# A change to a kernel

A Trainium2 kernel in Tile. Each change is traced through the code before it is run; then its result is given, and at the end why.

## The inputs

From the reference program:

~~~python
D_MODEL = 1024
BATCH = 1
SEQ = 256
DEPTH = 2
GRID_W = 64
CTX_LEN = 256
HEAD_DIM = 64
Q_BLOCK = 128
ROPE_THETA = 10000.0
EPS = 1e-6
N_EVEN = (DEPTH + 1) // 2
N_ODD = DEPTH // 2
A_WIDTH = D_MODEL // 2
A_GROUPS = A_WIDTH // HEAD_DIM
CHUNK = 128
B_HEADS = D_MODEL // (4 * HEAD_DIM)
B_WIDTH = B_HEADS * 2 * HEAD_DIM
E_SPLITS = (A_WIDTH, 2 * A_WIDTH, 2 * A_WIDTH + B_WIDTH, 2 * A_WIDTH + 2 * B_WIDTH)
E_IN = 2 * A_WIDTH + 3 * B_WIDTH
C_HEADS = (D_MODEL // 2) // HEAD_DIM
C_KV_HEADS = 2
C_GROUP = C_HEADS // C_KV_HEADS
C_WIDTH = C_HEADS * HEAD_DIM
C_KV_WIDTH = C_KV_HEADS * HEAD_DIM
D_WIDTH = D_MODEL // 2
D_BLOCKS = D_WIDTH // HEAD_DIM
CONV_W = 4
LRU_C = 8.0
O_SPLITS = (C_WIDTH, C_WIDTH + C_KV_WIDTH, C_WIDTH + 2 * C_KV_WIDTH, C_WIDTH + 2 * C_KV_WIDTH + D_WIDTH)
O_IN = C_WIDTH + 2 * C_KV_WIDTH + 2 * D_WIDTH
FFN_DIM = 2816
N_EXPERTS = 8
TOP_K = 2
kernel_name = 'hybrid_diffusion_gmlp_diffattn_gqa_rglru_moe'
~~~

The reference program's inputs, by name, type and shape:

~~~text
x: float32 [1, 256, 1024]
c: float32 [1, 1024]
ctx: float32 [1, 256, 1024]
c_ctx: float32 [1024]
w_mod: float32 [2, 1024, 6144]
b_mod: float32 [2, 6144]
norm_mix_g: float32 [2, 1024]
norm_ffn_g: float32 [2, 1024]
w_out: float32 [2, 1024, 1024]
e_w_in: float32 [1, 1024, 2560]
a_norm_g: float32 [1, 512]
a_ws: float32 [1, 8, 128, 128]
a_bs: float32 [1, 8, 128]
b_qnorm_g: float32 [1, 64]
b_knorm_g: float32 [1, 64]
b_lq1: float32 [1, 64]
b_lk1: float32 [1, 64]
b_lq2: float32 [1, 64]
b_lk2: float32 [1, 64]
b_subln_g: float32 [1, 128]
ffn_w1: float32 [1, 1024, 2816]
ffn_w3: float32 [1, 1024, 2816]
ffn_w2: float32 [1, 2816, 1024]
o_w_in: float32 [1, 1024, 1792]
c_qnorm_g: float32 [1, 64]
c_knorm_g: float32 [1, 64]
d_conv_w: float32 [1, 4, 512]
d_conv_b: float32 [1, 512]
d_wa: float32 [1, 2, 8, 64, 64]
d_ba: float32 [1, 2, 512]
d_wx: float32 [1, 2, 8, 64, 64]
d_bx: float32 [1, 2, 512]
d_lambda: float32 [1, 2, 512]
router_w: float32 [1, 1024, 8]
router_b: float32 [1, 8]
moe_w1: float32 [1, 8, 1024, 2816]
moe_w3: float32 [1, 8, 1024, 2816]
moe_w2: float32 [1, 8, 2816, 1024]
~~~

## The kernel

This version passes the check below. Parts that the changes do not touch are left out, as marked.

~~~python
import math
from collections import deque
from contextlib import ExitStack, nullcontext
import numpy as np
import concourse.bacc as bacc
import concourse.bass as bass
import concourse.tile as tile
from concourse import mybir
from concourse.bass_utils import run_bass_kernel_spmd
F32 = mybir.dt.float32
F32R = mybir.dt.float32r
I32 = mybir.dt.int32
# ... lines 13 to 15 left out
PSUM = bass.MemoryType.PSUM
SP = mybir.EngineType.SP
D = 1024
T = 256
FF = 2816
NE = 8
EPS = 1e-6
GRID_W = 64
LAM_INIT = 0.8 - 0.6 * math.exp(0.0)
C_ID, C_TRI, C_IOTA, C_IOTA2, C_COS, C_SIN, C_Z, C_Z1, C_LOW, C_E, C_CAP = 0, 128, 256, 384, 512, 640, 768, 832, 896, 960, 968
C_N = 976
GROUPS = (1, 5, 3, 3, 3, 2, 2, 2)
CAPS = tuple(32 * g for g in GROUPS)
BUNDLES = (
    (((0, 0),) * 4,),
    (tuple((1, g) for g in range(4)), ((1, 4), (2, 0), (2, 1), (2, 2))),
    (((5, 0), (5, 1), (6, 0), (6, 1)),),
# ... lines 33 to 41 stand in the diff
    c[:, C_ID:C_ID + 128] = np.eye(128)
    c[:, C_TRI:C_TRI + 128] = np.triu(np.ones((128, 128)), 1)
    c[:, C_IOTA:C_IOTA + 128] = np.arange(128)
    c[:, C_IOTA2:C_IOTA2 + 128] = np.arange(128) % 32
    half = 16
    freqs = np.float32(10000.0) ** (-np.arange(half, dtype=np.float32) / np.float32(half))
    t = np.arange(T)
    cos = np.zeros((T, 64), np.float32)
    sin = np.zeros((T, 64), np.float32)
    for a, pos in enumerate((t // GRID_W, t % GRID_W)):
# ... lines 52 to 69 left out
def layout(inputs):
    a = {n: np.ascontiguousarray(np.asarray(v)) for n, v in inputs.items()}
    wr = a["router_w"][0].reshape(8, 128, NE).transpose(1, 0, 2).reshape(128, 64)
    vec = np.concatenate([a[n].reshape(-1, 128).T for n, _ in SMALL] + [wr], axis=1)
# ... lines 74 to 77 left out
    gone = [n for n, _ in SMALL if n != "norm_ffn_g"] + ["router_w"]
    return {**{n: v for n, v in a.items() if n not in gone}, "vec": np.ascontiguousarray(vec), "brow": brow, "cst": shape_constants()}
FILL = dict(
    k0=((0, 6),), v0=((0, 8),), va0=((0, 7),), ua0=((0, 9), (0, 4), (0, 5)), out0=(),
# ... lines 82 to 85 left out
class Net:
    def __init__(self, tc, I, out):
        self.tc, self.nc, self.I, self.out = tc, tc.nc, I, out
# ... lines 89 to 91 left out
        self.ring = deque()
        self.eidx = None
        self.share = self.after = None
        self.tasks = []
        self.plan, self.pos = [], 0
    def spawn(self, gen, delay=0):
        task = [delay, gen]
        self.tasks.append(task)
        if delay <= 0:
            self.advance(task)
# ... lines 102 to 106 left out
    def pump(self, n=1):
        for _ in range(n):
# ... lines 109 to 112 left out
    def drain(self):
        while self.tasks:
            self.pump()
    def pool(self, name, bufs=1, **k):
        return self.tc.tile_pool(name=name, bufs=bufs, reuse_waits="tile", **k)
    def ps(self, name="ps"):
        return self.pp.tile([128, 512], F32, tag="ps", name=name)
    def row(self, name="row", dt=F32):
        return self.rp.tile([128, 512], dt, tag="row", name=name)
    def split(self, hi, lo, src):
        a = self.nc.scalar.activation(hi, src, AF.Copy)
        return a.ins, self.nc.vector.tensor_tensor(lo, src, hi, op=ALU.subtract).ins
    def extra_weights(self, pool, raw, split, last=None):
        if pool is None:
            self.ring = deque(x for x in self.ring if x[0] is self.wp)
            self.xw = None
        else:
            self.ring.extendleft([(pool, "raw", raw)] * raw)
            self.xw = (pool, raw, split)
        self.xend = 1 << 30 if last is None else 1 + max(i for i, w in enumerate(self.plan) if w["key"] == last)
    def wtile(self, kind, dt):
        if kind == "raw":
            pool, tag, bufs = self.ring[0]
            self.ring.rotate(-1)
            return pool.tile([128, 2048], dt, tag=tag, name="raw", bufs=bufs)
        more = 0 if self.xw is None else self.xw[2]
        i = self.cnt[kind] = self.cnt.get(kind, -1) + 1
        own = i % (2 + more) < 2
        return (self.wp if own else self.xw[0]).tile([128, 2048], dt, tag=kind, name=kind, bufs=2 if own else more)
    def plan_w(self, key, src, shape, split=True, late=False):
        parts = src if isinstance(src, list) else [(0, 128, src)]
        self.plan.append(dict(key=key, parts=parts, shape=shape, split=split, late=late, raw=None, hl=None))
    def ahead(self, raws=None, splits=None):
        more = self.xw or (None, 0, 0)
        raws = len(self.ring) if raws is None else raws
        splits = 1 + more[2] if splits is None else splits
        end = self.pos + raws if self.xw is None else min(self.pos + raws, self.xend)
        for w in self.plan[self.pos:end]:
            if w["late"] and self.eidx is None:
                break
            if w["raw"] is None:
                a, b = w["shape"]
                w["raw"] = self.wtile("raw", F32)[:, 0:a * b].rearrange("p (a b) -> p a b", a=a)
                for p0, p1, src in w["parts"]:
                    self.load = self.nc.sync.dma_start(w["raw"][p0:p1], src() if callable(src) else src)
            if w["split"] and splits > 0:
                splits -= 1
                if w["hl"] is None:
                    a, b = w["shape"]
                    hi, lo = (self.wtile(k, F32R)[:, 0:a * b].rearrange("p (a b) -> p a b", a=a) for k in ("whi", "wlo"))
                    nc, raw = self.nc, w["raw"]
                    nc.scalar.activation(hi, raw, AF.Copy)
                    n = 0 if self.share is None else int(self.share * b) // 32 * 32
                    nc.vector.tensor_tensor(lo[:, :, n:], raw[:, :, n:], hi[:, :, n:], op=ALU.subtract)
                    if n:
                        nc.gpsimd.tensor_tensor(lo[:, :, :n], raw[:, :, :n], hi[:, :, :n], op=ALU.subtract)
                    w["hl"] = (hi, lo)
    def W(self, key):
        w = self.plan[self.pos]
        assert w["key"] == key, (w["key"], key)
        self.ahead(None, 1 if w["split"] else 0)
        self.pos += 1
        self.last = w["raw"]
        return w["hl"] if w["split"] else w["raw"]
    def mm3(self, o, lh, ll, rh, rl, start, stop):
        mm = self.nc.tensor.matmul
        mm(o, lh, rh, start=start, stop=False)
        mm(o, lh, rl, start=False, stop=False)
        mm(o, ll, rh, start=False, stop=stop)
    def powm(self, out, ss, n):
        g = self.nc.gpsimd
        g.tensor_scalar(out, ss, 1.0 / n, EPS, op0=ALU.mult, op1=ALU.add)
        g.tensor_tensor(out, out, self.mhalf[:, 0:out.shape[-1]] if len(out.shape) == 2 else self.mhalf, op=ALU.pow)
    def setup(self):
        nc, I, es = self.nc, self.I, self.es
# ... lines 188 to 190 left out
        self.ring.extend([(self.wp, "raw", 3)] * 3)
        self.mp = es.enter_context(self.pool("small", bufs=2))
        self.dp = es.enter_context(self.pool("dram", space=bass.MemoryType.DRAM))
        self.pp = es.enter_context(self.pool("psum", bufs=8, space=PSUM))
        cp = self.cp
        vec = cp.tile([128, I["vec"].shape[1]], F32, name="vec")
        nc.sync.dma_start(vec, I["vec"])
        self.ahead(2, 0)
# ... lines 199 to 201 left out
        self.ident = cst[:, C_ID:C_ID + 128]
        X = self.xp.tile([128, 4, D], F32, name="X")
        self.X = X
        for b in range(4):
            nc.sync.dma_start(X[:, b], I["ctx" if b > 1 else "x"][0, (b % 2) * 128:(b % 2 + 1) * 128])
# ... lines 207 to 212 left out
        self.rows = ExitStack()
        self.rp = self.rows.enter_context(self.pool("rows", bufs=11, side="right"))
        self.hs = ExitStack()
# ... lines 216 to 271 left out
        nc, I, cp, cst = self.nc, self.I, self.cp, self.cst
# ... lines 273 to 304 left out
    def mod_chunk(self, l, ci, delay=1):
        nc, I = self.nc, self.I
        s, half = ci // 2, ci % 2
        ps = self.ps("pmod")
        for h in range(2):
            raw = self.W(("mod", l, ci, h))
            for k in range(4):
                nc.tensor.matmul(ps[k * 32:k * 32 + 32], self.cv[:, h * 4 + k], raw[:, k], start=h == 0, stop=h == 1,
                                 tile_position=(0, 32 * k))
# ... lines 314 to 343 left out
    def mod_vec(self, p, l, ci, delay):
        v = self.nc.vector
        s, half = ci // 2, ci % 2
        acc = [p.tile([128, 512], F32, tag="macc", name="macc", bufs=4) for _ in range(1 if l == 1 and s > 1 else 2)]
# ... lines 348 to 403 left out
    def rms(self, b, scratch):
        nc = self.nc
        ss = self.mp.tile([128, 2], F32, tag="ss", name="ss", bufs=8)
# ... lines 407 to 416 left out
    def norm_T(self, l, which, b, xn, k4):
        nc = self.nc
        ks = slice(k4 * 4, k4 * 4 + 4)
# ... lines 420 to 424 left out
        pt = self.ps("ptn")
# ... lines 426 to 438 left out
    def norm_block(self, l, which, b, ready=None):
# ... lines 440 to 446 left out
    def until(self, cond):
        while not cond():
            self.pump()
# ... lines 450 to 453 left out
    def rows_half(self, key, h, ps, blocks, n, w=None):
        nk = 2048 // n
        hi, lo = self.W((key, h)) if w is None else w
        for k in range(nk):
            kk = h * nk + k
            for i, b in enumerate(blocks):
                bs = slice(b * 128, (b + 1) * 128)
# ... lines 461 to 466 left out
        ps = [self.ps() for _ in blocks]
# ... lines 468 to 470 left out
    def rows_pairs(self, key, done):
        w = [self.W((key, 0)), self.W((key, 1))]
        for p in range(2):
            ps = [self.ps() for _ in range(2)]
            for kk in range(8):
                hi, lo = w[kk // 4]
                for i in range(2):
                    bs = slice((p * 2 + i) * 128, (p * 2 + i + 1) * 128)
# ... lines 479 to 484 left out
    def head_norm_rope(self, ps, nh, tabs, b, perm=False):
# ... lines 486 to 488 left out
        ss = self.mp.tile([128, 8], F32, tag="hss", name="hss", bufs=4)[:, 0:nh]
# ... lines 490 to 492 left out
        nc.vector.tensor_reduce(ss, v3(t1), axis=AX.X, op=ALU.add)
        self.powm(rs, ss, 64)
        if perm:
            src = ps.rearrange("p (n g d) -> p n g d", n=2, d=64)
            dst = qn.rearrange("p (g n d) -> p n g d", n=2, d=64)
# ... lines 498 to 517 left out
        nc.scalar.activation(out, ps, AF.Copy, scale=0.5)
# ... lines 519 to 524 left out
        self.nc.vector.tensor_tensor(lo, ps, hi, op=ALU.subtract)
# ... lines 526 to 530 left out
    def out_proj(self, l, y_tile, yT, blocks, halves, gates, done):
        nc = self.nc
        order = [h * 4 + k for h in halves for k in range(4)]
# ... lines 534 to 539 left out
        def mm(kk, b, ps, w):
            bs = slice(b * 128, (b + 1) * 128)
            self.mm3(ps, yT[0][:, kk, bs], yT[1][:, kk, bs], w[0][:, kk % 4], w[1][:, kk % 4], kk == order[0], kk == order[-1])
        y_tile(order[0])
        y_tile(order[1])
        ps = [self.ps() for _ in blocks]
# ... lines 546 to 575 left out
    def attend0(self, b, h, po, qT, kT, v, yb):
# ... lines 577 to 579 left out
        Ps, ss = [], []
        for c in range(2):
# ... lines 582 to 584 left out
            P = self.row("P")
# ... lines 586 to 594 left out
        pt = self.ps("pt")
        for kb in range(nk // 128):
            nc.tensor.transpose(pt[:, kb * 128:(kb + 1) * 128], Ps[0][:, kb * 128:(kb + 1) * 128], self.ident)
        PT = self.row("PT")
# ... lines 599 to 612 left out
        nc.vector.tensor_tensor(v3(yb), v3(po), r4.unsqueeze(2).broadcast_to([128, 4, 128]), op=ALU.mult)
        nc.gpsimd.tensor_tensor(v3(yb), v3(yb), self.sub.unsqueeze(1).broadcast_to([128, 4, 128]), op=ALU.mult)
    def startup(self, mp):
        nc = self.nc
        X4 = range(4)
        with self.pool("start") as p:
# ... lines 619 to 621 left out
            def turn(b, xn):
                for k4 in range(2):
# ... lines 624 to 626 left out
                    dst = xT[:, k4 * 4:k4 * 4 + 4, b * 128:(b + 1) * 128]
# ... lines 628 to 632 left out
            def modulate(k4):
                ks = slice(k4 * 4, k4 * 4 + 4)
# ... lines 635 to 638 left out
                for k in range(k4 * 4, k4 * 4 + 4):
# ... lines 640 to 643 left out
                    last = self.split(self.hT[0][:, k], self.hT[1][:, k], t)
# ... lines 645 to 658 left out
            last = modulate(0)
# ... lines 660 to 663 left out
            last = modulate(1)
# ... lines 665 to 669 left out
    def layer0_mixer(self):
        nc, I = self.nc, self.I
# ... lines 672 to 675 left out
        ps = self.startup(p)
        with self.pool("mix0b") as p:
# ... lines 678 to 683 left out
            ready = set()
# ... lines 685 to 705 left out
            def attention():
                while len(ready) < 8:
                    yield 1
                for b in X4:
                    po = self.ps("po")
# ... lines 711 to 714 left out
            gated = set()
            def va_block(b, ps):
# ... lines 717 to 719 left out
                ss = self.mp.tile([128, 1], F32, tag="ss", name="ss", bufs=8)
# ... lines 721 to 738 left out
            def gmlp():
                while len(gated) < 8:
                    yield 1
                for g2 in range(4):
                    pm = self.ps("pm")
                    for i in range(2):
                        g = g2 * 2 + i
                        gs = slice(g * 64, (g + 1) * 64)
                        o = pm[:, i * 256:(i + 1) * 256].rearrange("p (b d) -> p b d", b=4)
                        nc.tensor.matmul(o, wsT[:, g], vg[:, :, gs], start=True, stop=True)
                        bs = self.col[:, self.o_a_bs + g:self.o_a_bs + g + 1]
# ... lines 750 to 769 left out
    def plan_ffn(self):
        I = self.I
        last = FF // 256 - 1
# ... lines 773 to 783 left out
    def ffn0(self):
        nc = self.nc
        with self.pool("ffn") as p, self.pool("ffnw") as wx:
            Y = p.tile([128, 4, D], F32, name="Y")
            self.extra_weights(wx, 2, 0, ("ffn_w2", FF // 256 - 1))
            last = FF // 256 - 1
            def hidden(c):
# ... lines 791 to 794 left out
                po = {(f, m): self.ps("ph") for f in range(2) for m in range(2)} if c == 0 else {}
# ... lines 796 to 818 left out
            def down(cs, gs):
                ws = [self.W(("ffn_w2", c)) for c in cs]
                steps = [(g, w, f) for g, w in zip(gs, ws) for f in range(2)]
                for b2 in range(2):
                    py = {(b, n): self.ps("py") for b in (0, 1) for n in (0, 1)}
                    for i, ((gh, gl), w, f) in enumerate(steps):
                        for b in range(2):
                            bs = slice((b2 * 2 + b) * 128, (b2 * 2 + b + 1) * 128)
# ... lines 827 to 861 left out
        for m, dst in enumerate((rs, ivs)):
# ... lines 863 to 905 left out
    def attend1(self, b, g, po, S, qT, kT, v, yr):
        nc = self.nc
        Ps = []
        for n in range(2):
# ... lines 910 to 912 left out
            P = self.row("P")
# ... lines 914 to 917 left out
        for n in range(2):
            pt = self.ps("pt")
            for kb in range(4):
                nc.tensor.transpose(pt[:, kb * 128:(kb + 1) * 128], Ps[n][:, kb * 128:(kb + 1) * 128], self.ident)
            PT = self.row("PT")
# ... lines 923 to 945 left out
    def layer1_mixer(self, p, yr):
        nc, I = self.nc, self.I
# ... lines 948 to 952 left out
        ready = self.ready
        with ExitStack() as es:
# ... lines 955 to 967 left out
            As = (xd, self.X[:, 2:4].rearrange("p b (h n) -> p (b h) n", n=512))
            self.until(lambda: {0, 1} <= ready)
            def q_block(b, ps):
# ... lines 971 to 973 left out
                for g in range(4):
                    nc.tensor.transpose(pt[:, g * 128:(g + 1) * 128], o[:, g * 128:(g + 1) * 128], self.ident)
                nc.scalar.activation(qT[:, :, b * 128:(b + 1) * 128], pt.rearrange("p (g t) -> p g t", g=4), AF.Copy)
                ready.add(("q", b))
            def q_proj():
                ps = self.rows_proj("q", range(2), 512)
                for b in range(2):
                    self.spawn(q_block(b, ps[b]), 2 * b)
            def kv_block(b, ps):
                nc.scalar.activation(v[:, b], ps[:, 128:256], AF.Copy)
# ... lines 984 to 986 left out
                nc.tensor.transpose(pt[:, 0:128], o, self.ident)
                nc.vector.tensor_copy(kT[:, b * 128:(b + 1) * 128], pt[:, 0:128])
                ready.add(("k", b))
            def kv_proj():
                hi, lo = self.W(("kv", 0))
                for pair in range(2):
                    self.until(lambda: {2 * pair, 2 * pair + 1} <= ready)
                    ps = [self.ps() for _ in range(2)]
                    for k in range(8):
                        for i in range(2):
                            bs = slice((pair * 2 + i) * 128, (pair * 2 + i + 1) * 128)
                            self.mm3(ps[i][:, 0:256], self.hT[0][:, k, bs], self.hT[1][:, k, bs], hi[:, k], lo[:, k], k == 0, k == 7)
                        if k % 2 == 1:
                            self.pump()
                        if k == 3 and pair == 0:
                            self.ahead()
                    for i in range(2):
                        self.spawn(kv_block(pair * 2 + i, ps[i]), 2 * i)
            def attention():
                while not all((n, b) in ready for n in "qk" for b in range(2 if n == "q" else 4)):
                    yield 1
                for b in range(2):
                    po = self.ps("po")
                    S = self.mp.tile([128, 8], F32, tag="ssum8", name="ssum8", bufs=2)
                    for g in range(4):
                        self.spawn(self.attend1(b, g, po, S, qT, kT, v, yr))
# ... lines 1013 to 1020 left out
            def xr_proj():
                for c in range(2):
                    hi, lo = self.W(("xr", c))
                    for f in range(2):
# ... lines 1025 to 1027 left out
                        for k in range(8):
# ... lines 1029 to 1031 left out
                            if k == 3 and f == 0:
                                self.ahead()
                        conv(t, ps)
                        self.spawn(self.lru_tile(t, bd, xd, rs, ivs, As), 5)
                        if t == 2:
                            self.spawn(attention())
            def gate_tile(t, ps):
                yield from self.gelu(gate[:, t], ps)
                ready.add(("gate", t))
            def gate_proj():
                for c in range(2):
                    hi, lo = self.W(("g", c))
                    for f in range(2):
                        cs = slice(f * 128, (f + 1) * 128)
                        ps = self.ps()
                        for k in range(8):
# ... lines 1048 to 1050 left out
                            if k == 3 and f == 0:
                                self.ahead()
                        self.spawn(gate_tile(c * 2 + f, ps[:, 0:256]))
# ... lines 1054 to 1056 left out
            self.spawn(self.lru(R, rs, ivs, As, gate, yr))
            xr_proj()
            gate_proj()
            self.hs.close()
            self.drain()
    def moe_consts(self, p):
        nc, v = self.nc, self.nc.vector
        AB = p.tile([128, 2, 8], F32, name="AB")
        self.BA = p.tile([128, 2, D], F32, tag="xt", name="BA", bufs=1)
        for i in range(2):
            self.mod_wide(None, 1, 3 + i, out=self.BA[:, i], col=AB[:, i])
        for half in range(2):
            gr = self.row("gr")
# ... lines 1070 to 1079 left out
        v.tensor_reduce(sb, wb.rearrange("p k e -> p e k"), axis=AX.X, op=ALU.add)
# ... lines 1081 to 1083 left out
        self.ss = p.tile([128, 2, 2], F32, name="ssr")
# ... lines 1085 to 1088 left out
    def ranks(self, t, out, x, n):
        v = self.nc.vector
        m = x.shape[1]
# ... lines 1092 to 1096 left out
        v.tensor_tensor(eq, a, b, op=ALU.is_equal)
        v.tensor_tensor(eq, eq, low.unsqueeze(1).broadcast_to([128, m, n, n]), op=ALU.mult)
        v.tensor_tensor(gt, gt, eq, op=ALU.add)
        v.tensor_reduce(out, gt, axis=AX.X, op=ALU.add)
    def moe_norm(self, b, c):
        nc, v = self.nc, self.nc.vector
        cs = slice(c * 512, (c + 1) * 512)
        x, hr = self.X[:, b], self.X[:, 2 + b]
        B2, A2 = self.BA[:, 0], self.BA[:, 1]
        nc.scalar.activation(self.row("sq"), x[:, cs], AF.Square, accum_out=self.ss[:, b, c:c + 1])
        if c:
            rs = self.mp.tile([128, 1], F32, tag="rs", name="rs", bufs=8)
            nc.gpsimd.tensor_tensor(rs, self.ss[:, b, 0:1], self.ss[:, b, 1:2], op=ALU.add)
            self.powm(rs, rs, D)
        yield 1 if c else 3 + b
        pt = self.ps("pth")
        for k in range(4):
            nc.tensor.transpose(pt[:, k * 128:(k + 1) * 128], x[:, (c * 4 + k) * 128:(c * 4 + k + 1) * 128], self.ident)
        xT = self.row("xT")
        nc.scalar.activation(xT, pt, AF.Copy)
        (v if c else nc.gpsimd).tensor_tensor(hr[:, cs], x[:, cs], A2[:, cs], op=ALU.mult)
# ... lines 1118 to 1123 left out
            v.tensor_tensor(self.lb, pb[:, 0:8], self.rb, op=ALU.add)
        pl = self.pl[b][:, 0:8]
        for k in range(4):
            nc.tensor.matmul(pl, xT[:, k * 128:(k + 1) * 128], self.wrA[:, c * 4 + k], start=c + k == 0, stop=c * 4 + k == 7)
        if c:
            v.scalar_tensor_tensor(self.lg[:, b], pl, rs, self.lb, op0=ALU.mult, op1=ALU.add)
            rank = self.rt.tile([128, 1, 8], F32, name=f"rank{b}")
            self.ranks(self.rt, rank, self.lg[:, b:b + 1], 8)
            last = v.tensor_scalar(self.V[:, 4 + b], rank[:, 0], 1.5, None, op0=ALU.is_lt)
            with self.tc.issue_after(last.ins):
# ... lines 1134 to 1145 stand in the diff
        nc.tensor.matmul(pc[:, 16:24], self.ones, sel[:, 0], start=True, stop=False)
        nc.tensor.matmul(pc[:, 16:24], tri, sel[:, 1], start=False, stop=True)
        nc.tensor.matmul(pc[:, 0:8], self.ones, sel[:, 0], start=True, stop=False)
        nc.tensor.matmul(pc[:, 0:8], self.ones, sel[:, 1], start=False, stop=True)
        v.tensor_copy(V[:, 1:4], pc[:, 0:24].rearrange("p (a e) -> p a e", a=3))
        self.slot = p.tile([128, 2, 8], F32, name="slot")
        S = p.tile([128, 8, 8], F32, name="S")
        def slots(r, src):
            v.scalar_tensor_tensor(self.slot[:, :, r], src[:, 2:4, r], 1.0, src[:, 4:6, r], op0=ALU.add, op1=ALU.mult)
            v.tensor_scalar(self.slot[:, :, r], self.slot[:, :, r], -1.0, None, op0=ALU.add)
# ... lines 1156 to 1160 left out
        R = p.tile([128, 7, 7], F32, tag="eq8", name="R", bufs=1)
        v.tensor_tensor(R, rk.broadcast_to([128, 7, 7]), cst[:, C_E:C_E + 7].unsqueeze(2).broadcast_to([128, 7, 7]), op=ALU.is_equal)
        def order(n, dst, src):
            VR = self.row("VR")[:, 0:n * 49].rearrange("p (n a b) -> p n a b", n=n, a=7)
            v.tensor_tensor(VR, src[:, :, 1:8].unsqueeze(2).broadcast_to([128, n, 7, 7]), R.unsqueeze(1).broadcast_to([128, n, 7, 7]), op=ALU.mult)
            v.tensor_copy(dst[:, :, 0:1], src[:, :, 0:1])
            v.tensor_reduce(dst[:, :, 1:8], VR, axis=AX.X, op=ALU.add)
        order(6, S[:, 0:6], V)
# ... lines 1169 to 1174 left out
        v.tensor_reduce(over[:, 0:1], over, axis=AX.X, op=ALU.max)
        v.tensor_copy(ints[:, 16:17], over[:, 0:1])
        self.ints = ints
        slots(slice(1, 8), S)
        mx = t.tile([128, 2], F32, name="mx")
        b8 = lambda a: a.unsqueeze(2).broadcast_to([128, 2, 8])
        v.tensor_reduce(mx, lg, axis=AX.X, op=ALU.max)
        v.tensor_tensor(lg, lg, b8(mx), op=ALU.subtract)
        nc.scalar.activation(lg, lg, AF.Exp)
        v.tensor_tensor(lg, lg, sel, op=ALU.mult)
        v.tensor_reduce(mx, lg, axis=AX.X, op=ALU.add)
        v.reciprocal(mx, mx)
# ... lines 1187 to 1199 stand in the diff
        with self.tc.issue_after(self.after) if self.after is not None else nullcontext():
# ... lines 1201 to 1248 stand in the diff
            return w[:, rows, cols].rearrange("o (k p) f -> p (o k) f", p=128)
        return src
    @staticmethod
    def moe_steps(order):
        return [(b, order[:i].count(b)) for i, b in enumerate(order)]
    @staticmethod
    def moe_phases(n):
        yield "up", 0, 0
        yield "up", 0, 1
# ... lines 1258 to 1263 left out
    def experts_of(bundle):
        return sorted({r for quad in bundle for r, _ in quad})
    def plan_moe(self, tag, bundles, order):
        steps = self.moe_steps(order)
        for kind, t, m in self.moe_phases(len(steps)):
            bundle = bundles[steps[t][0]]
            c0, n = CHUNKS[steps[t][1]]
            for i in range(4 if kind == "up" else n // 256):
                for r in self.experts_of(bundle):
                    if kind == "up":
                        src = self.moe_src(("moe_w1", "moe_w3")[m], r, slice(i * 256, (i + 1) * 256), slice(c0, c0 + n))
                        self.plan_w((tag, kind, t, m, i, r), src, (2, n), False, r > 0)
# ... lines 1276 to 1295 stand in the diff
            m = min(n // 2, 512)
            return [slice(c, c + m) for c in range(0, n, m)]
        def places(quad, n):
            return n // 8 if is_alone(quad) else 128
        def product(bundle, quad, out, lhs, w, cs, first, last):
            n = cs.stop - cs.start
            if len(self.experts_of(bundle)) == 1:
                mm(out[:, 0:n], lhs, w[quad[0][0]][:, cs], start=first, stop=last)
                return
            for s, (r, _) in enumerate(quad):
                ss = slice(s * 32, s * 32 + 32)
                mm(out[ss, 0:n], lhs[:, ss], w[r][:, cs], start=first, stop=last, tile_position=(0, s * 32))
        def product_alone(out, lhs, w, n, first, last):
            for s in range(n // 256):
                mm(out[s * 32:s * 32 + 32, 0:256], lhs, w[:, s * 256:(s + 1) * 256], start=first, stop=last, tile_position=(0, s * 32))
        def up(t, m):
            b, c = steps[t]
            n = CHUNKS[c][1]
            bundle = bundles[b]
            ph = [[self.ps("ph") for _ in parts(quad, n)] for quad in bundle]
            for i in range(4):
                w = {r: self.W((tag, "up", t, m, i, r)) for r in self.experts_of(bundle)}
                for k in range(2):
                    kk = i * 2 + k
                    wk = {r: x[:, k] for r, x in w.items()}
                    for q, quad in enumerate(bundle):
                        lhs = ready[b][q][0][:, kk]
                        if is_alone(quad):
                            product_alone(ph[q][0], lhs, wk[quad[0][0]], n, kk == 0, kk == 7)
                        else:
                            for h, cs in enumerate(parts(quad, n)):
                                product(bundle, quad, ph[q][h], lhs, wk, cs, kk == 0, kk == 7)
                        self.pump()
                self.ahead()
            if m == 0:
                st[t] = [[p.tile([128, 512], F32, tag="silu", name="silu", bufs=4) for _ in x] for x in ph]
            for q, quad in enumerate(bundle):
                for h, cs in enumerate(parts(quad, n)):
                    ps, wd = slice(0, places(quad, n)), cs.stop - cs.start
                    s, o = st[t][q][h][ps, 0:wd], ph[q][h][ps, 0:wd]
# ... lines 1336 to 1339 left out
        def turn(t):
            b, c = steps[t]
            n = CHUNKS[c][1]
            hid = []
            for q, quad in enumerate(bundles[b]):
                g = p.tile([128, 8, 128], F32, tag="gt", name="gt", bufs=2)
                m = places(quad, n)
                for h, cs in enumerate(parts(quad, n)):
                    pt = self.ps("ptg")
                    nf = (cs.stop - cs.start) // 128
                    for f in range(nf):
                        nc.tensor.transpose(pt[:, f * m:(f + 1) * m], st[t][q][h][0:m, f * 128:(f + 1) * 128], self.ident[0:m, 0:m])
                    dst = g[:, h * nf:(h + 1) * nf, 0:m]
                    src = pt[:, 0:nf * m].rearrange("p (f t) -> p f t", f=nf)
                    if h:
                        v.tensor_copy(dst, src)
                    else:
                        nc.scalar.activation(dst, src, AF.Copy)
                    yield 1
                hid.append(g)
            st[t] = hid
        def gated(b, q, y, cs, ps=slice(0, 128)):
            gs = ready[b][q][2]
            return v.scalar_tensor_tensor(y[0], y[1], gs[ps], self.G2[ps, cs], op0=ALU.mult, op1=ALU.mult)
        def scatter(b, ys, h):
            for b2 in range(2):
                po = self.ps("po")
                for q, y in enumerate(ys):
                    PT = ready[b][q][1][:, b2]
                    for i, x in enumerate(y):
                        one = PT if x.dtype == F32R else PT.bitcast(F32)
                        mm(po, one, x, start=q + i == 0, stop=q + 1 == len(ys) and i + 1 == len(y))
# ... lines 1372 to 1393 stand in the diff
                ys = []
                for q in range(len(bundle)):
                    y = acc[b][q][:, cs]
                    gated(b, q, (y, y), cs)
                    hi, lo = self.row("yh", F32R), self.row("yl", F32R)
                    self.split(hi, lo, y)
                    ys.append((hi, lo))
                yield 2
                yield from scatter(b, ys, h)
        def down(t, final):
            b, c = steps[t]
            n = CHUNKS[c][1]
            bundle = bundles[b]
            py = [[self.ps("py") for _ in parts(quad, D)] for quad in bundle]
            ni = n // 256
            for i in range(ni):
                w = {r: self.W((tag, "down", t, 0, i, r)) for r in self.experts_of(bundle)}
                for hs in ((0,), (1,)) if i == ni - 1 else ((0, 1),):
                    for f in range(2):
# ... lines 1413 to 1415 left out
                        for q, quad in enumerate(bundle):
                            g = st[t][q]
                            if is_alone(quad):
                                if 0 in hs:
                                    s = ff // 2 * 32
                                    product_alone(py[q][0], g[:, ff % 2, s:s + 32], wf[quad[0][0]], D, a, z)
                            else:
                                for h in hs:
                                    product(bundle, quad, py[q][h], g[:, ff], wf, parts(quad, D)[h], a, z)
                            self.pump()
                self.ahead()
            if final:
# ... lines 1428 to 1434 stand in the diff
                    y, o = acc[b][q][:, cs], py[q][h][:, 0:cs.stop - cs.start]
                    if c == 0:
                        nc.scalar.activation(y, o, AF.Copy)
# ... lines 1438 to 1443 stand in the diff
                for q in range(len(py)):
                    y = p.tile([128, 512], F32, tag="silu", name="yend", bufs=4)
# ... lines 1446 to 1514 stand in the diff
                cs = slice(m * 512, (m + 1) * 512)
                self.nc.sync.dma_start(self.out[0, b * 128:(b + 1) * 128, cs], self.X[:, b, cs])
    def build(self):
        nc, I = self.nc, self.I
        w = I["e_w_in"][0]
        self.plan_mod((0, 0))
        self.plan_rows("q0", w[:, 1024:1536], 512)
        q1 = self.plan.pop()
        self.plan_mod((0, 2), (0, 1), (0, 3))
        self.plan.append(q1)
        for nm, c0 in (("k0", 1536), ("v0", 2048), ("va0", 512), ("ua0", 0)):
# ... lines 1526 to 1532 left out
        self.plan_moe(0, BUNDLES, ORDER)
        self.setup()
        self.ready0, self.ready = set(), set()
# ... lines 1536 to 1539 left out
        with self.pool("yr", bufs=4) as yp:
            yr = [yp.tile([128, 512], F32, tag="row", name="yr") for _ in range(4)]
# ... lines 1542 to 1544 left out
            with self.pool("moea") as p, self.pool("ga1") as gp, self.pool("moew") as wx:
                self.pa = p
                self.rows.close()
                self.rp = self.rows.enter_context(self.pool("rows1", bufs=7, side="right"))
                with self.pool("yT1", side="right") as yp1:
                    yT = [yp1.tile([128, 8, 256], F32R, name="y1" + s) for s in "hl"]
                    self.extra_weights(wx, EXTRA, 0)
# ... lines 1552 to 1554 left out
                    def y_tile(t):
                        if t < 4:
                            pt = self.ps()[:, 0:256]
                            for b in range(2):
                                nc.tensor.transpose(pt[:, b * 128:(b + 1) * 128], yr[b][:, t * 128:(t + 1) * 128], self.ident)
# ... lines 1560 to 1562 left out
                    self.out_proj(1, y_tile, yT, range(2), (1, 0), G, lambda b, c: self.spawn(self.moe_norm(b, c)))
                    self.drain()
                self.rows.close()
# ... lines 1566 to 1570 left out
def kernel(**inputs):
    arrs = layout(inputs)
    nc = bacc.Bacc("TRN2", target_bir_lowering=False, num_devices=1)
    I = {n: nc.dram_tensor(f"in_{n}_dram", a.shape, mybir.dt.from_np(a.dtype), kind="ExternalInput").ap() for n, a in arrs.items()}
    out = nc.dram_tensor("out_0_dram", (1, T, D), F32, kind="ExternalOutput").ap()
# ... lines 1576 to 1579 left out
~~~

## The check

Each version is built for the chip and then run in the instruction-level simulator with its race detector on. The run must end, and the outputs must be finite and agree with the reference within bounds. A version can fail by a data race, a semaphore race, a deadlock, NaN or inf, wrong values, a read of memory that it has not written, or a refusal by the build. The simulator fills memory that was never written with NaN and refuses most reads of bytes that still belong to an earlier tile. Tile gives a tile its slot at its first write; tiles of one tag take their slots in the order in which the code first writes them, while other ready work may be reordered; a deadlock over slots is found when the kernel is built. The race detector takes semaphore waits and drains, with what follows from them, as order. Queue order serves between TensorE's matmuls and transposes, except in the row-tile case below; on another engine it does not order a compute instruction's write after an earlier compute instruction's read, whatever the distance. It also counts as data races, when nothing orders them, two engines on one PSUM bank and 32-partition quadrant, reads included; two matmuls from different row tiles of one tiling mode into one bank and quadrant; and two Pool instructions in which different Q7 cores both read or both write the same 16 partitions, the cores being counted from each operand's start partition. A wait on an engine's compute instruction covers its earlier compute instructions. Most reads of SBUF or PSUM bytes last written under another tensor's name are refused, padding included.

## Change 1, to the kernel above

~~~diff
--- before.py
+++ after.py
@@ -33,9 +33,10 @@
     (((3, 0), (3, 1), (3, 2), (4, 0)), ((4, 1), (4, 2), (7, 0), (7, 1))),
 )
 LEFT = (7, 3, 5, 3, 1, 2, 1, 1)
-EXTRA = 6
+EXTRA = 4
 CHUNKS = ((0, 1024), (1024, 1024), (2048, 768))
-ORDER = (0, 0, 1, 2, 0, 1, 2, 1, 2, 3, 3, 3)
+ORDER = (0, 3, 1, 0, 3, 1, 2, 2, 1, 3, 2, 0)
+GATHERS = ((3,), (1, 2))
 LRU_GROUPS = ((0, 1), (2, 3))
 def shape_constants():
     c = np.zeros((128, C_N), np.float32)
@@ -1134,12 +1135,16 @@
                 for h in range(2):
                     hs = slice(h * 512, (h + 1) * 512)
                     v.scalar_tensor_tensor(hr[:, hs], hr[:, hs], rs, B2[:, hs], op0=ALU.mult, op1=ALU.add)
+            if b == 0:
+                self.hd = self.dp.tile([T, D], F32, name="dramh")
+            nc.scalar.dma_start(self.hd[b * 128:(b + 1) * 128], hr)
     def route(self, p, t, first):
         nc, v = self.nc, self.nc.vector
         cst = self.cst
         lg, V = self.lg, self.V
         gate = t.tile([128, 2, 8], F32, name="gate")
         sel = V[:, 4:6]
+        self.gate_s = None
         tri = cst[:, C_TRI:C_TRI + 128]
         pc = self.ps()
         nc.tensor.matmul(pc[:, 8:16], tri, sel[:, 0], start=True, stop=True)
@@ -1187,13 +1192,14 @@
         v.tensor_tensor(gate, lg, b8(mx), op=ALU.mult)
         order(2, S[:, 6:8], gate)
         self.gate_s = S[:, 6:8]
-    def dispatch(self, p, quad, X, out):
+    def dispatch(self, p, quads, Xs, outs, done=None):
         nc, v = self.nc, self.nc.vector
-        alone = quad[0] == quad[1]
-        P = p.tile([128, 2, 128], F32R, tag="P1h", name="P1h", bufs=2)
+        alone = quads[0][0] == quads[0][1]
+        width = 128 * len(quads)
+        P = [self.row("P", F32R)[:, 0:width] for _ in range(2)]
         runs = []
-        for s, (r, g) in enumerate(quad):
-            if runs and runs[-1][0] == r:
+        for s, (r, g) in enumerate(x for quad in quads for x in quad):
+            if runs and runs[-1][0] == r and (alone or runs[-1][1] + runs[-1][3] == 32 * g) and 32 * s % 128:
                 runs[-1][3] += 32
             else:
                 runs.append([r, 32 * g, 32 * s, 32])
@@ -1201,48 +1207,50 @@
             for r, base, c, n in runs:
                 iota = self.cst[:, (C_IOTA2 if alone else C_IOTA):][:, 0:n]
                 for b in range(2):
-                    v.tensor_scalar(P[:, b, c:c + n], iota, float(base), self.slot[:, b, r:r + 1], op0=ALU.add, op1=ALU.is_equal)
+                    v.tensor_scalar(P[b][:, c:c + n], iota, float(base), self.slot[:, b, r:r + 1], op0=ALU.add, op1=ALU.is_equal)
         yield 1
-        rows = []
-        for m in range(2):
+        n = 32 if alone else width
+        each = min(8, 512 // n)
+        for k0 in range(0, 8, each):
             pg = self.ps("pg")
-            for i, (src, b) in enumerate(((self.hh, 0), (self.hl, 0), (self.hh, 1), (self.hl, 1))):
-                nc.tensor.matmul(pg, P[:, b], src[:, b, m * 512:(m + 1) * 512], start=i == 0, stop=i == 3)
-            g = self.row("g")
-            if m:
-                v.tensor_copy(g, pg)
+            for k in range(each):
+                o = pg[:, k * n:(k + 1) * n]
+                ks = slice((k0 + k) * 128, (k0 + k + 1) * 128)
+                for i, (src, b) in enumerate(((self.hh, 0), (self.hl, 0), (self.hh, 1), (self.hl, 1))):
+                    nc.tensor.matmul(o, src[:, b, ks], P[b][:, 0:n], start=i == 0, stop=i == 3)
+            m = n // len(quads)
+            for q, X in enumerate(Xs):
+                dst = X[:, k0:k0 + each]
+                src = pg[:, 0:each * n].rearrange("p (k t) -> p k t", k=each)[:, :, q * m:(q + 1) * m]
+                if (k0 // each + q) % 2:
+                    v.tensor_copy(dst, src)
+                else:
+                    nc.scalar.activation(dst, src, AF.Copy)
+            yield 1
+        if done is not None:
+            done()
+        while self.gate_s is None:
+            yield 1
+        for q, (quad, X, out) in enumerate(zip(quads, Xs, outs)):
+            pt = self.ps("ptd")
+            qs = slice(q * 128, (q + 1) * 128)
+            for b in range(2):
+                nc.tensor.transpose(pt[:, b * 128:(b + 1) * 128], P[b][:, qs].bitcast(F32), self.ident)
+            for b in range(2):
+                nc.tensor.matmul(pt[:, 256:264], P[b][:, qs].bitcast(F32), self.gate_s[:, b], start=b == 0, stop=b == 1)
+            PT = p.tile([128, 2, 128], F32R, tag="PT1h", name="PT1h", bufs=6)
+            gs = p.tile([128, 1], F32, tag="gs", name="gs", bufs=6)
+            v.tensor_copy(PT, pt[:, 0:256].rearrange("p (b t) -> p b t", b=2))
+            if len({r for r, _ in quad}) == 1:
+                after = v.tensor_copy(gs, pt[:, 256 + quad[0][0]:257 + quad[0][0]])
             else:
-                nc.scalar.activation(g, pg, AF.Copy)
-            rows.append(g)
-        yield 1
-        for m in range(2):
-            pg = self.ps("pgt")
-            for k in range(4):
-                nc.tensor.transpose(pg[:, k * 128:(k + 1) * 128], rows[m][:, k * 128:(k + 1) * 128], self.ident)
-            dst = X[:, m * 4:m * 4 + 4]
-            src = pg.rearrange("p (k t) -> p k t", k=4)[:, :, 0:dst.shape[2]]
-            if m:
-                v.tensor_copy(dst, src)
-            else:
-                nc.scalar.activation(dst, src, AF.Copy)
-        yield 1
-        pt = self.ps("ptd")
-        for b in range(2):
-            nc.tensor.transpose(pt[:, b * 128:(b + 1) * 128], P[:, b].bitcast(F32), self.ident)
-        for b in range(2):
-            nc.tensor.matmul(pt[:, 256:264], P[:, b].bitcast(F32), self.gate_s[:, b], start=b == 0, stop=b == 1)
-        PT = p.tile([128, 2, 128], F32R, tag="PT1h", name="PT1h", bufs=6)
-        gs = p.tile([128, 1], F32, tag="gs", name="gs", bufs=6)
-        v.tensor_copy(PT, pt[:, 0:256].rearrange("p (b t) -> p b t", b=2))
-        if len(runs) == 1:
-            after = v.tensor_copy(gs, pt[:, 256 + runs[0][0]:257 + runs[0][0]])
-        else:
-            for s, (r, _) in enumerate(quad):
-                ss = slice(s * 32, s * 32 + 32)
-                after = v.tensor_copy(gs[ss], pt[ss, 256 + r:257 + r])
-        if self.after is None:
-            self.after = after.ins
-        out.append((X, PT, gs))
+                for s, (r, _) in enumerate(quad):
+                    ss = slice(s * 32, s * 32 + 32)
+                    after = v.tensor_copy(gs[ss], pt[ss, 256 + r:257 + r])
+            if self.after is None:
+                self.after = after.ins
+            out.append((X, PT, gs))
+            yield 1
     def moe_src(self, nm, r, rows, cols):
         def src():
             w = self.I[nm][0, 0:1] if r == 0 else self.I[nm][0, bass.ds(self.eidx[r], 1)]
@@ -1276,20 +1284,13 @@
                     else:
                         src = self.moe_src("moe_w2", r, slice(c0 + i * 256, c0 + (i + 1) * 256), slice(0, D))
                         self.plan_w((tag, kind, t, m, i, r), src, (2, D), False, r > 0)
-    def experts(self, p, tag, bundles, order, started=None):
+    def experts(self, p, tag, bundles, order, ready):
         nc, v = self.nc, self.nc.vector
         mm = nc.tensor.matmul
         steps = self.moe_steps(order)
-        ready = {0: started} if started is not None else {}
-        acc, st = {}, {}
+        acc, st, turns = {}, {}, []
         def is_alone(quad):
             return quad[0] == quad[1]
-        def start(b):
-            ready[b] = []
-            n = len(bundles[b])
-            X = self.pa.tile([128, n, 8, 128], F32, tag="xt" if n > 1 else "xq", name="xt", bufs=1)
-            for q, quad in enumerate(bundles[b]):
-                self.spawn(self.dispatch(p, quad, X[:, q], ready[b]))
         def parts(quad, n):
             if is_alone(quad):
                 return [slice(0, 256)]
@@ -1372,22 +1373,30 @@
                 x = self.X[:, b2, h * 512:(h + 1) * 512]
                 v.tensor_tensor(x, x, po, op=ALU.add)
                 yield 1
+        def in_turn(gen):
+            while turns:
+                yield 1
+            turns.append(gen)
+            yield from gen
+            turns.clear()
+        def scatter_alone(PT, y):
+            po = [self.ps("po") for _ in range(4)]
+            for b2 in range(2):
+                for s in range(4):
+                    ss = slice(s * 32, s * 32 + 32)
+                    mm(po[s][:, b2 * 256:(b2 + 1) * 256], PT[ss, b2].bitcast(F32), y[ss], start=True, stop=True, tile_position=(s * 32, 0))
+            for s in range(4):
+                x = self.X[:, 0:2, s * 256:(s + 1) * 256]
+                v.tensor_tensor(x, x, po[s].rearrange("p (b n) -> p b n", b=2), op=ALU.add)
+            yield 1
         def finish(b):
             bundle = bundles[b]
             for q, quad in enumerate(bundle):
                 if is_alone(quad):
-                    y, PT = acc[b][q], ready[b][q][1]
-                    for s in range(4):
-                        ss = slice(s * 32, s * 32 + 32)
-                        gated(b, q, (y[ss], y[ss]), slice(s * 256, s * 256 + 256), ss)
+                    y = acc[b][q]
+                    v.scalar_tensor_tensor(y, y, ready[b][q][2], self.G2q, op0=ALU.mult, op1=ALU.mult)
                     yield 2
-                    for b2 in range(2):
-                        for s in range(4):
-                            ss, cs = slice(s * 32, s * 32 + 32), slice(s * 256, s * 256 + 256)
-                            po = self.ps("po")[:, 0:256]
-                            mm(po, PT[ss, b2].bitcast(F32), y[ss], start=True, stop=True, tile_position=(s * 32, 0))
-                            v.tensor_tensor(self.X[:, b2, cs], self.X[:, b2, cs], po, op=ALU.add)
-                        yield 1
+                    yield from scatter_alone(ready[b][q][1], y)
                     return
             for h in range(2):
                 cs = slice(h * 512, h * 512 + 512)
@@ -1428,7 +1437,7 @@
                 return py
             if c == 0:
                 acc[b] = [p.tile([128, 256], F32, tag="yq", name="yacc", bufs=1) if is_alone(quad) else
-                          self.X[:, 2 + q] if b == 1 else p.tile([128, D], F32, tag="yacc", name="yacc", bufs=2)
+                          self.X[:, 2 + q] if b == 1 else p.tile([128, D], F32, tag="yacc", name="yacc", bufs=3)
                           for q, quad in enumerate(bundle)]
             for q, quad in enumerate(bundle):
                 for h, cs in enumerate(parts(quad, D)):
@@ -1438,6 +1447,11 @@
                     else:
                         v.tensor_tensor(y, y, o, op=ALU.add)
         def end(b, py):
+            if is_alone(bundles[b][0]):
+                y = p.tile([128, 256], F32, tag="yq", name="yend", bufs=1)
+                v.scalar_tensor_tensor(y, py[0][0][:, 0:256], ready[b][0][2], self.G2q, op0=ALU.mult, op1=ALU.mult)
+                yield from scatter_alone(ready[b][0][1], y)
+                return
             for h in range(2):
                 cs = slice(h * 512, h * 512 + 512)
                 ys = []
@@ -1446,69 +1460,91 @@
                     gated(b, q, (y, py[q][h]), cs)
                     ys.append((y,))
                 yield from scatter(b, ys, h)
-        def begin(i):
-            if i < len(steps) and steps[i][1] == 0 and steps[i][0] not in ready:
-                start(steps[i][0])
-        begin(0)
         n = len(steps)
         for kind, t, m in self.moe_phases(n):
             b, c = steps[t]
             if kind == "up":
                 if m == 0:
-                    if c == 0:
-                        self.until(lambda: len(ready[b]) == len(bundles[b]))
-                    begin(t + 1)
+                    self.until(lambda: len(ready[b]) == len(bundles[b]))
                 up(t, m)
                 if m == 1:
                     self.spawn(turn(t), 1)
             else:
                 self.until(lambda: not isinstance(st[t][0], list))
                 if t == n - 1:
-                    self.spawn(finish(b))
+                    self.spawn(in_turn(finish(b)))
                 py = down(t, t == n - 1)
                 if t == n - 1:
                     self.drain()
                     for _ in end(b, py):
                         pass
                 elif c == len(CHUNKS) - 1 and t < n - 1:
-                    self.spawn(finish(b))
+                    self.spawn(in_turn(finish(b)))
         self.drain()
     def moe(self, gp):
         nc = self.nc
         self.ring.extendleft([(self.wp, kind, 2) for kind in ("whi", "wlo") for _ in range(2)])
         self.ahead()
         with self.pool("moeb") as p:
-            self.hh = p.tile([128, 2, D], F32R, name="hh")
-            self.hl = p.tile([128, 2, D], F32R, name="hl")
-            for b in range(2):
-                nc.scalar.activation(self.hh[:, b], self.X[:, 2 + b], AF.Copy)
-                for h in range(2):
-                    hs = slice(h * 512, (h + 1) * 512)
-                    last = (nc.vector if b else nc.gpsimd).tensor_tensor(self.hl[:, b, hs], self.X[:, 2 + b, hs], self.hh[:, b, hs].bitcast(F32), op=ALU.subtract)
-            zero = []
+            self.split_rows(p)
+            ready = {b: [] for b in range(len(BUNDLES))}
             def gate2():
                 yield 16
                 self.G2, = self.mod_wide(gp, 1, 5)
+                self.G2q = self.pa.tile([128, 256], F32, name="G2q")
+                for i in range(4):
+                    ss = slice(i * 32, i * 32 + 32)
+                    nc.gpsimd.tensor_copy(self.G2q[ss], self.G2[ss, i * 256:(i + 1) * 256])
             def first():
                 X = self.pa.tile([128, 8, 32], F32, tag="xa", name="xa")
-                self.spawn(self.dispatch(p, BUNDLES[0][0], X, zero))
+                self.spawn(self.dispatch(p, BUNDLES[0], [X], [ready[0]]))
+            def gathered():
+                self.ring.extendleft([(p, "hl", 1), (p, "hh", 1)])
             with self.pool("route") as t:
                 self.route(self.pa, t, first)
+            self.ahead()
+            tiles = {}
+            for i, bs in enumerate(GATHERS):
+                for b in bs:
+                    n = len(BUNDLES[b])
+                    X = self.pa.tile([128, n, 8, 128], F32, tag="xq" if n == 1 else f"xt{i or ''}", name="xt", bufs=1)
+                    tiles[b] = [X[:, q] for q in range(n)]
+            def gathers():
+                for i, bs in enumerate(GATHERS):
+                    quads, Xs, outs = ([f(b, q) for b in bs for q in range(len(BUNDLES[b]))] for f in
+                                       (lambda b, q: BUNDLES[b][q], lambda b, q: tiles[b][q], lambda b, q: ready[b]))
+                    yield from self.dispatch(p, quads, Xs, outs, gathered if i == len(GATHERS) - 1 else None)
+            self.spawn(gathers())
             self.spawn(gate2())
-            self.ahead()
-            self.experts(p, 0, BUNDLES, ORDER, zero)
+            self.experts(p, 0, BUNDLES, ORDER, ready)
             self.store()
             any_over = nc.values_load(self.ints[0:1, 16:17], min_val=0, max_val=1)
             with self.tc.If(any_over > 0):
+                self.ring = deque(x for x in self.ring if x[0] is not p)
+                for b in range(2):
+                    nc.sync.dma_start(self.X[:, 2 + b], self.hd[b * 128:(b + 1) * 128])
+                self.split_rows(p)
                 for r in range(NE):
                     over = nc.values_load(self.ints[0:1, 8 + r:9 + r], min_val=0, max_val=1)
                     with self.tc.If(over > 0):
-                        bundles = (tuple(tuple((r, g + j) for j in range(4)) for g in range(GROUPS[r], GROUPS[r] + LEFT[r], 4)),)
+                        quads = tuple(tuple((r, g + j) for j in range(4)) for g in range(GROUPS[r], GROUPS[r] + LEFT[r], 4))
                         self.after = None
-                        self.plan_moe(1 + r, bundles, (0,) * 3)
-                        self.experts(p, 1 + r, bundles, (0,) * 3)
+                        ready = {0: []}
+                        X = self.pa.tile([128, len(quads), 8, 128], F32, tag="xt", name="xt", bufs=1)
+                        self.spawn(self.dispatch(p, quads, [X[:, q] for q in range(len(quads))], [ready[0] for _ in quads]))
+                        self.plan_moe(1 + r, (quads,), (0,) * 3)
+                        self.experts(p, 1 + r, (quads,), (0,) * 3, ready)
                 self.store()
             self.extra_weights(None, 0, 0)
+    def split_rows(self, p):
+        nc = self.nc
+        self.hh = p.tile([128, 2, D], F32R, tag="hh", name="hh", bufs=1)
+        self.hl = p.tile([128, 2, D], F32R, tag="hl", name="hl", bufs=1)
+        for b in range(2):
+            nc.scalar.activation(self.hh[:, b], self.X[:, 2 + b], AF.Copy)
+            for h in range(2):
+                hs = slice(h * 512, (h + 1) * 512)
+                (nc.vector if b else nc.gpsimd).tensor_tensor(self.hl[:, b, hs], self.X[:, 2 + b, hs], self.hh[:, b, hs].bitcast(F32), op=ALU.subtract)
     def store(self):
         for m in range(2):
             for b in range(2):
~~~

### Trace

1. The diff, hunk by hunk.
- Constants: `EXTRA` 6 to 4 (raw weight slots in `wx`), a new `ORDER` ending in bundle 0, new `GATHERS`.
- `moe_norm`: new DRAM tile `hd`, filled from `hr` by a ScalarE-queue DMA.
- `route`: `self.gate_s = None` at entry.
- `dispatch`: several quads at once; `P` from the `row` pool; the gather matmul writes the transposed layout directly into `pg`; `done()` hook; tags `PT1h`, `gs` unchanged.
- `experts`: `start` and `begin` removed, `ready` passed in, `turns` added.
- `in_turn`, `scatter_alone` (four `po` banks, row tiles), `G2q` in `finish`.
- `yacc` bufs 2 to 3.
- `end`: alone branch with tile `yend` on tag `yq`, bufs 1.
- Main loop: `until` before every first up phase; `in_turn(finish(b))`.
- `moe`: `split_rows`, `G2q` by Pool copies, tags `xt` and `xt1`, `hh`/`hl` slots join the weight ring, reload from `hd` in the overflow branch.

2. `ORDER` counts: bundle 0 at t=0,3,11; bundle 3 at 1,4,9; bundle 1 at 2,5,8; bundle 2 at 6,7,10. Three chunks each. `finish` is spawned for bundle 1 at t=8, bundle 3 at t=9, bundle 2 at t=10 and bundle 0 at t=11. Non-alone accumulators: bundle 3 takes two `yacc`, bundle 2 takes one, bundle 1 uses `X[:, 2 + q]`. Three live tiles against `bufs=3`, which fits exactly.

3. Gather shapes. `GATHERS[0]` has 2 quads: width 256, `each` = 2, four trips; `o` = columns 0:256 and 256:512 of `pg`. `GATHERS[1]` has 3 quads: width 384, `each` = 1, eight trips, `m` = 128. Alone: n = 32, `each` = 8, `pg[:, 0:256]`, `X` is [128, 8, 32]. The groups in one bank run one after another: group k finishes its four matmuls before group k+1 sets `start`. The Trainium skill, "PSUM — Partial Sum Buffer", states that the first-matmul flag clears bits and leaves data, so earlier results survive.

4. Do two engines read one `pg` bank? With k0=0, q=0 goes to ScalarE and q=1 to VectorE, same bank, all quadrants. Both read one pool tile, and Tile orders same-bank pairs of two engines within a tensor. Closed by both `src` views being cut from the one `pg`.

5. Runs. The condition `32 * s % 128` breaks a run at each quad boundary. Bundle 1 with 2: (1,0..3) base 0, column 0, n=128; (1,4) base 128, column 128, n=32; (2,0..2) base 0, column 160, n=96; (5,0..1) column 256, n=64; (6,0..1) column 320, n=64. All 384 columns are written and n never exceeds the 128 iota columns. Alone: one run, n=128 on `C_IOTA2`, giving four replicas of 32 slots.

6. Row pool. `P[0]` and `P[1]` stay live across `while self.gate_s is None` for the alone dispatch, while `route` takes `VR` rows: three live rows. The size of the row pool after `self.rows.close()` at line 1565 stands in left-out lines. The removed `g` rows free two slots, so demand in a dispatch stays at two.

7. Tags `xt`, `xt1`, `xq`. Bundle 3 takes `xt` ([128,2,8,128], 8 KiB, as `BA`); its first write follows the last `BA` read in `moe_norm`. Bundle 1 takes `xt1`, bundle 2 takes `xq`. `PT1h`: 1+2+3 = 6 tiles against `bufs=6`. Growth: `xt1` +8, `yacc` +4, `G2q` +1, `P1h` −2, `EXTRA` −16 KiB: a net fall of 5 KiB across the pools.

8. `hh`/`hl` in the ring. `gathered()` runs after the last gather matmul is traced, so each `raw` tile on tag `hh` ([128, 2048] fp32, 8 KiB, the size of `hh`) follows all reads of the old tile. Each raw tile is wholly written by DMA before use; for the 768 chunk only `0:a*b` is viewed. In the branch the ring drops pool `p` entries, and `split_rows` makes fresh tiles from `X[:, 2+b]`, reloaded from `hd`, which `moe_norm` wrote for both b. Bundle 1's first write to `X[:, 2+q]` is ordered after the `hd` DMA read and the `split_rows` reads on tile `X`.

9. Tag `yq`, bufs 1, last step. Bundle 0 holds `yacc` (tag `yq`) from down at t=0, added to at t=3. At t=11 `finish(0)` is spawned before `down`, which returns `py` without touching `acc`. `finish` gates `yacc` and scatters it with matmuls and adds into `X`. After `drain`, `end` writes `yend` into the same slot. Does `yacc`'s release depend on `yend`? Its readers are the `scatter_alone` matmuls, traced earlier, needing four PSUM banks. `down` at t=11 holds one `py` bank, since the alone quad has one part, so five of eight banks suffice. No cycle appears here.

10. PSUM under `in_turn`. `finish(1)` at t=8 allocates `po` one at a time while up phases hold `ph`. Bundle 3 up at chunk 768 or 1024: two quads × two parts = 4 banks; down also 4. `moe_phases` is left out. Slots come from a free pool and each `po` is released after one VectorE add. `in_turn` lets only one finish run at a time. Pressure is lower at the end than with two-quad bundle 3 last, as before.

11. `scatter_alone` row tiles. `po[s]` is written only from row tile `s*32`, for b2 = 0 and 1 at disjoint columns, each matmul with start and stop. Four live tiles hold four banks, so no two row tiles meet in one bank at once; slot reuse goes through release. The add covers `X[:, 0:2, s*256:(s+1)*256]` against `po[s]` viewed as [2, 256], matching b2. `product_alone` puts column chunk s on partitions `s*32`, and `G2q[ss]` holds `G2[ss, i*256:]`, the same pairing as the old `gated` calls.

12. The four Pool copies into `G2q`. Each reads `G2[ss]` and writes `G2q[ss]` on partitions 0, 32, 64, 96. The Trainium skill, "GPSIMD Engine Reference", warns that consecutive Pool instructions do not order the cores. The rule concerns two instructions touching the same 16 partitions; these four touch disjoint partitions on both sides. Input and output of each copy start on the same partition. The VectorE readers of `G2q` are ordered by the tile dependency. `G2q` exists after 16 pumps, long before t=11.

13. Operands. `src[:, b, ks]` is F32R stationary, `P` is F32R moving, with n = 32, 128, 256 or 384, all within one bank. `end` reads one PSUM tensor, with a pointer scalar and one SBUF tensor, all from partition 0, and `py[0][0][:, 0:256]` is written on all 128 partitions because D // 256 = 4. The `hd` DMA is fp32 to fp32 on the ScalarE queue, no cast.

14. `self.after`. The second dispatches are issued after the alone dispatch's `gs` copy if set. That dispatch is spawned inside `route`; with `gate_s` unset it waits and `gathers` may begin with `self.after` None, which only omits an ordering hint. `self.slot[:, :, 1:8]` is written in `route` before `gathers` is spawned.

15. Weighing. No printed line yields a certain fault. Possible ones are a slot deadlock through the ring's `hh`/`hl` slots or PSUM at build, then lack of space in `moeb`. The riskiest new access is the weight DMA into the `hh` slot, closed by `done()` standing after the last gather matmul. The forecast is a pass.

Verdict before the run: it passes the check (chance of passing: 66 in 100).

### Result

The version passed the check. It also gave the right result on a Trainium2 chip.

## Why change 1 passed

A near version failed with a data race:

~~~text
PsumBankConflict: PSUM bank conflict (core 0): PE WRITE(po_10946) and the earlier PE WRITE(po_10946) both use PSUM bank 0, partitions 0-31, and nothing orders them: the earlier instruction is PE instruction #6799 and engine PE is only synchronized with PE instructions through #6790. PSUM collision: two Tensor Engine matmuls from different row tiles (stationary operands at SBUF partitions 0 and 32, tiling mode 32x128) write the same PSUM bank quadrant (partitions 0-127 and 0-127) without ordering. The PE array runs different row tiles of one tiling mode concurrently; on trn2 this is NRT error 1004 (PSUM_COLLISION) at 4 or more fp32 columns per matmul and silently wrong sums at 1-2 columns.
[cut]
~~~

From that version to this one:

~~~diff
--- before.py
+++ after.py
@@ -1381,13 +1381,13 @@
             turns.clear()
         def scatter_alone(PT, y):
+            po = [self.ps("po") for _ in range(4)]
             for b2 in range(2):
-                for h in range(2):
-                    po = self.ps("po")
-                    for i in range(2):
-                        ss = slice((2 * h + i) * 32, (2 * h + i) * 32 + 32)
-                        mm(po[:, i * 256:(i + 1) * 256], PT[ss, b2].bitcast(F32), y[ss], start=True, stop=True, tile_position=(ss.start, 0))
-                    x = self.X[:, b2, h * 512:(h + 1) * 512]
-                    v.tensor_tensor(x, x, po, op=ALU.add)
-                yield 1
+                for s in range(4):
+                    ss = slice(s * 32, s * 32 + 32)
+                    mm(po[s][:, b2 * 256:(b2 + 1) * 256], PT[ss, b2].bitcast(F32), y[ss], start=True, stop=True, tile_position=(s * 32, 0))
+            for s in range(4):
+                x = self.X[:, 0:2, s * 256:(s + 1) * 256]
+                v.tensor_tensor(x, x, po[s].rearrange("p (b n) -> p b n", b=2), op=ALU.add)
+            yield 1
         def finish(b):
             bundle = bundles[b]
~~~

The scatter for the alone quad uses four row tiles, `tile_position=(s * 32, 0)`, each writing all 128 output partitions. The deciding rule is in the Trainium skill, "PSUM — Partial Sum Buffer": matmuls from different row tiles of one tiling mode must not write one bank and quadrant at once, and queue order does not separate them. The message states the same rule.

The near version took one `po` per `h` and looped `for i in range(2)`, so row tiles at partitions 0 and 32 wrote columns 0:256 and 256:512 of one tile. The message names stationary operands at partitions 0 and 32, one tile `po_10946`, bank 0, and PE #6799 unordered. Disjoint columns did not help.

`po = [self.ps("po") for _ in range(4)]` keeps this version right: `po[s]` is written only by row tile `s * 32`, once per `b2`, so its two matmuls share a row tile and queue order serves. Each `ps` tile is [128, 512] fp32, a whole bank. The earlier kernel was safe through a fresh `po = self.ps("po")[:, 0:256]` per matmul.

At 256 columns per matmul the message predicts error 1004 for the near version on trn2 (no chip run of it is shown). This version gave the right result on a chip.

The trace in hindsight. Step 11 decided it: one bank per row tile. One sentence of step 10 fails a count, as shown below. Step 15 ranked the weight DMA into the `hh` slot as the riskiest access; the near version's failure points to `scatter_alone` instead. Steps 6 and 10 rested on left-out lines (row pool size, `moe_phases`), and step 10's "Pressure is lower at the end" does not hold: the last step now has one `py` and the four `po` of `scatter_alone`, five banks, where bundle 3 had four `py` and one `po` at a time, also five. The result settles the slot-deadlock and space doubts at build. Step 8's overflow branch depends on `any_over`; whether it ran is not shown.

To carry over. When a change packs several matmuls with different row `tile_position` values into fewer PSUM tiles, list the row tiles that write each tile: among matmuls of one tiling mode, a bank and quadrant may be shared by unordered matmuls of one row tile only, even at disjoint columns.
